# A change to a kernel

A Trainium2 kernel in Tile. Each change is traced through the code before it is run; then its result is given, and at the end why.

## The inputs

From the reference program:

~~~python
D_MODEL = 1024
BATCH = 1
SEQ = 1024
DEPTH = 1
HEAD_DIM = 64
N_FOX_HEADS = 8
N_SB_HEADS = 8
FOX_WIDTH = N_FOX_HEADS * HEAD_DIM
SB_WIDTH = N_SB_HEADS * HEAD_DIM
MIX_WIDTH = FOX_WIDTH + SB_WIDTH
IN_COLS = 3 * FOX_WIDTH + 3 * SB_WIDTH + N_FOX_HEADS
Q_BLOCK = 128
N_MEM = 256
N_MEM_HEADS = 4
MEM_HEAD_DIM = D_MODEL // N_MEM_HEADS
D_FF = ((8 * D_MODEL // 3 + 255) // 256) * 256
CONV_WIDTH = 3
EPS = 1e-6
kernel_name = "hybrid_fox_stickbreak_memxattn_convffn"
_drawn_inputs = setup_inputs
def setup_inputs(seed: int = 0) -> dict:
    key = jax.random.key(seed)
    ks = jax.random.split(key, 24)
    f32 = jnp.float32
    def nrm(k, shape, fan_in):
        return jax.random.normal(k, shape, f32) * (fan_in ** -0.5)
    def gain(k, shape):
        return 1.0 + 0.02 * jax.random.normal(k, shape, f32)
    return {
        "x": jax.random.normal(ks[0], (BATCH, SEQ, D_MODEL), f32),
        "mem": jax.random.normal(ks[1], (BATCH, N_MEM, D_MODEL), f32),
        "attn_norm_g": gain(ks[2], (DEPTH, D_MODEL)),
        "w_in": nrm(ks[3], (DEPTH, D_MODEL, IN_COLS), D_MODEL),
        "b_forget": jnp.linspace(1.0, 6.0, N_FOX_HEADS, dtype=f32)[None, :]
                    + 0.1 * jax.random.normal(ks[4], (DEPTH, N_FOX_HEADS), f32),
        "fox_out_g": gain(ks[5], (DEPTH, FOX_WIDTH)),
        "sb_out_g": gain(ks[6], (DEPTH, SB_WIDTH)),
        "w_out": nrm(ks[7], (DEPTH, MIX_WIDTH, D_MODEL), MIX_WIDTH),
        "xattn_norm_g": gain(ks[8], (DEPTH, D_MODEL)),
        "mem_norm_g": gain(ks[9], (DEPTH, D_MODEL)),
        "w_mq": nrm(ks[10], (DEPTH, D_MODEL, D_MODEL), D_MODEL),
        "w_mkv": nrm(ks[11], (DEPTH, D_MODEL, 2 * D_MODEL), D_MODEL),
        "w_mo": nrm(ks[12], (DEPTH, D_MODEL, D_MODEL), D_MODEL),
        "ffn_norm_g": gain(ks[13], (DEPTH, D_MODEL)),
        "w_up": nrm(ks[14], (DEPTH, D_MODEL, 2 * D_FF), D_MODEL),
        "conv_w": nrm(ks[15], (DEPTH, CONV_WIDTH, 2 * D_FF), CONV_WIDTH),
        "conv_b": 0.02 * jax.random.normal(ks[16], (DEPTH, 2 * D_FF), f32),
        "w_down": nrm(ks[17], (DEPTH, D_FF, D_MODEL), D_FF),
        "final_norm_g": gain(ks[18], (D_MODEL,)),
    }
def setup_inputs(seed=0):
    import zlib
    import numpy as np
    out = dict(_drawn_inputs(seed))
    spreads = {}
    factors = {'attn_norm_g': 2.669,
     'fox_out_g': 5.226,
     'sb_out_g': 5.088,
     'xattn_norm_g': 8.0,
     'mem_norm_g': 8.0,
     'ffn_norm_g': 4.772,
     'conv_b': 4.984,
     'final_norm_g': 2.903}
    for name, (base, spread) in spreads.items():
        noise = np.random.default_rng([zlib.crc32(name.encode()), seed]).standard_normal(out[name].shape)
        drawn = base * np.exp(spread * noise) if base else spread * noise
        out[name] = __import__('jax').numpy.asarray(drawn.astype(out[name].dtype))
    for name, factor in factors.items():
        out[name] = (out[name] * factor).astype(out[name].dtype)
    return out
~~~

## The kernel

This version passes the check below.

~~~python
from contextlib import ExitStack
import concourse.bass as bass
import concourse.tile as tile
from concourse import mybir
from concourse._compat import with_exitstack
from concourse.masks import make_identity
F32 = mybir.dt.float32
F32R = mybir.dt.float32r
BF16 = mybir.dt.bfloat16
AF = mybir.ActivationFunctionType
ALU = mybir.AluOpType
AX = mybir.AxisListType
PSUM = bass.MemoryType.PSUM
DRAM = bass.MemoryType.DRAM
P = 128
D = 1024
KC = D // P
S = 1024
TB = S // P
NMEM = 256
FF = 2816
NFB = FF // P
HD = 64
STAGE = 99
NEG = -1.0e30
EPS = 1.0e-6
KINDS = ("s", "f")
FF_GROUPS = [2] * 11
C_ATTN = 0
C_OUTG = 8
C_XATTN = 16
C_MEM = 24
C_FFN = 32
C_CW = 40
C_CB = C_CW + 3 * 2 * NFB
NPCOL = C_CB + 2 * NFB
@with_exitstack
def hybrid_block(ctx, tc, x, mem, w, wf, pcol, bfg, fing, out):
    nc = tc.nc
    V, A, G, T = nc.vector, nc.scalar, nc.gpsimd, nc.tensor
    const = ctx.enter_context(tc.tile_pool(name="const", bufs=1))
    small = ctx.enter_context(tc.tile_pool(name="small", bufs=4))
    dram = ctx.enter_context(tc.tile_pool(name="dram", bufs=1, space=DRAM))
    x1_d = dram.tile([S, D], F32, name="x1_d")
    mT_d = dram.tile([P, 4096], F32R, name="mT_d")
    mix_d = [[dram.tile([P, S], F32R, name=f"mix_d{a}_{kc}") for kc in range(KC)] for a in range(2)]
    negc_d = dram.tile([8, S], F32, name="negc_d")
    ident = const.tile([P, P], F32, name="ident")
    make_identity(nc, ident)
    identb = const.tile([P, P], BF16, name="identb")
    V.tensor_copy(identb, ident)
    mask_f = const.tile([P, P], BF16, name="mask_f")
    mask_s = const.tile([P, P], BF16, name="mask_s")
    ones = const.tile([P, 1], F32, name="ones")
    V.memset(ones, 1.0)
    mhalf = const.tile([P, 8], F32, name="mhalf")
    V.memset(mhalf, -0.5)
    pc = const.tile([P, NPCOL], F32, name="pc")
    bf = const.tile([8, 1], F32, name="bf")
    wfh = const.tile([P, KC, 8], F32R, name="wfh")
    wfl = const.tile([P, KC, 8], F32R, name="wfl")
    def col(c):
        return pc[:, c:c + 1]
    A.preload_act_table_set("natural_log_exp_and_others")
    def rsqrt_mean(dst, ss, n, cnt):
        V.tensor_scalar(out=dst[:, :n], in0=ss[:, :n], scalar1=1.0 / cnt, scalar2=EPS,
                        op0=ALU.mult, op1=ALU.add)
        G.tensor_tensor(dst[:, :n], dst[:, :n], mhalf[:, :n], op=ALU.pow)
    def make_w(rp, wp):
        def get(i):
            hi = wp.tile([P, 1024], F32R, tag="whi", name=f"whi{i}")
            lo = wp.tile([P, 1024], F32R, tag="wlo", name=f"wlo{i}")
            for c in (slice(0, 512), slice(512, 1024)):
                raw = rp.tile([P, 512], F32, tag="wraw", name=f"wraw{i}", bufs=3)
                nc.sync.dma_start(raw, w[i, :, c])
                G.tensor_scalar(out=hi[:, c], in0=raw, scalar1=1.0, scalar2=0.0, op0=ALU.mult, op1=ALU.add)
                V.tensor_tensor(lo[:, c], raw, hi[:, c].bitcast(F32), op=ALU.subtract)
            return hi, lo
        return get
    def mm3(o, lt, rt, start, stop):
        T.matmul(o, lt[0], rt[0], start=start, stop=False)
        T.matmul(o, lt[0], rt[1], start=False, stop=False)
        T.matmul(o, lt[1], rt[0], start=False, stop=stop)
    def split(hi, lo, ps, scale):
        if isinstance(scale, float):
            A.activation(hi, ps, AF.Copy, scale=scale)
        else:
            A.activation(hi, ps, AF.Identity, scale=scale)
        V.scalar_tensor_tensor(out=lo, in0=ps, scalar=scale, in1=hi.bitcast(F32),
                               op0=ALU.mult, op1=ALU.subtract)
    def norm_half(src_tiles, gcol, hi, lo, pst, wk, n=4, tags=(("T", 2),), xtag="xn"):
        ss = small.tile([P, 4], F32, tag="ss", name="ss")
        rs = small.tile([P, 4], F32, tag="rs", name="rs")
        xn = []
        for j in range(n):
            xs = src_tiles[j]
            t = wk.tile([P, D], F32, tag=xtag, name="xn")
            A.activation(t, xs, AF.Square, accum_out=ss[:, j:j + 1])
            rsqrt_mean(rs[:, j:j + 1], ss[:, j:j + 1], 1, D)
            V.tensor_scalar(out=t, in0=xs, scalar1=rs[:, j:j + 1], scalar2=None, op0=ALU.mult)
            xn.append(t)
        for kc in range(KC):
            tg, nb = tags[kc % len(tags)]
            pt = pst.tile([P, 512], F32, tag=tg, name="ptn", bufs=nb)
            for j in range(n):
                T.transpose(pt[:, j * P:(j + 1) * P], xn[j][:, kc * P:(kc + 1) * P], ident)
            split(hi[kc], lo[kc], pt[:, :n * P], col(gcol + kc))
    ti = 0
    wp = ctx.enter_context(tc.tile_pool(name="wp", bufs=2, reuse_waits="tile"))
    getw = make_w(wp, wp)
    slot_pool = {}
    ta = ctx.enter_context(tc.tile_pool(name="ta", bufs=1, reuse_waits="tile"))
    tb_ = ctx.enter_context(tc.tile_pool(name="tb", bufs=1, side="right", reuse_waits="tile"))
    slot_pool.update({0: ta, 3: ta, 1: tb_, 2: tb_})
    def slot(k, nm, kc=KC):
        t = slot_pool[k].tile([P, 4096], F32R, tag=f"t{k}", name=nm)
        return t.rearrange("p (k c) -> p k c", k=kc)
    qkp = {"s": ctx.enter_context(tc.tile_pool(name="qks", bufs=2, reuse_waits="tile"))}
    vp = ctx.enter_context(tc.tile_pool(name="vp", bufs=3, reuse_waits="tile"))
    def slot_list(k, nm, kc=KC):
        t = slot(k, nm, kc)
        return [t[:, i, :] for i in range(kc)]
    def half(k, l, nm):
        return slot_list(k, nm + "h"), slot_list(l, nm + "l")
    def eight(nm, n):
        t = [qkp["s"].tile([P, 1024], F32R, tag=g, name=f"{nm}_{g}{i}", bufs=b)
             for g, b, i in (("q", 2, 0), ("q", 2, 1), ("k1", 2, 0), ("k1", 2, 1), ("k2", 1, 0))]
        v5 = vp.tile([P, 2, 1024], F32R, tag="v", name=nm + "_v0")
        v7 = vp.tile([P, 2, 1024], F32R, tag="v", name=nm + "_v1")
        t += [v5[:, 0, :], v5[:, 1, :], v7[:, 0, :]]
        w_ = 4096 // n
        t = [x_[:, c:c + w_] for x_ in t for c in range(0, 1024, w_)]
        return t[:n], t[n:]
    att = ExitStack()
    ps = att.enter_context(tc.tile_pool(name="ps", bufs=2, space=PSUM, reuse_waits="tile"))
    hT = [half(0, 1, "h1_0"), half(2, 3, "h1_1")]
    with tc.tile_pool(name="nx", bufs=4, side="right", reuse_waits="tile") as nx:
        for th in range(2):
            xt = []
            for j in range(4):
                t = nx.tile([P, D], F32, tag="xin", name="xin")
                nc.sync.dma_start(t, x[(4 * th + j) * P:(4 * th + j + 1) * P, :])
                xt.append(t)
            if th == 0:
                nc.scalar.dma_start(pc, pcol)
                nc.scalar.dma_start(bf, bfg)
            norm_half(xt, C_ATTN, hT[th][0], hT[th][1], ps, nx, tags=(("T", 2), ("S", 3)))
        xt = []
        for j in range(2):
            t = nx.tile([P, D], F32, tag="xin", name="mrow")
            nc.sync.dma_start(t, mem[j * P:(j + 1) * P, :])
            xt.append(t)
        mT_ = nx.tile([P, KC, 512], F32R, name="mT0", bufs=1)
        norm_half(xt, C_MEM, *[[mT_[:, kc, a * NMEM:(a + 1) * NMEM] for kc in range(KC)] for a in range(2)], ps, nx, n=2, tags=(("T", 2), ("S", 3)))
        nc.sync.dma_start(mT_d.bitcast(F32), mT_.rearrange("p k c -> p (k c)").bitcast(F32))
        zb = nx.tile([P, P], F32, name="zb", bufs=1)
        V.memset(zb, 0.0)
        G.affine_select(out=mask_f, in_=zb, compare_op=ALU.is_ge, fill=NEG, base=0,
                        pattern=[[-1, P]], channel_multiplier=1)
        G.affine_select(out=mask_s, in_=zb, compare_op=ALU.is_ge, fill=NEG, base=-1,
                        pattern=[[-1, P]], channel_multiplier=1)
        wfr = nx.tile([P, KC, 8], F32, name="wfr", bufs=1)
        nc.scalar.dma_start(wfr, wf)
        A.activation(wfh, wfr, AF.Copy)
        V.tensor_tensor(wfl, wfr, wfh.bitcast(F32), op=ALU.subtract)
    qkp["f"] = att.enter_context(tc.tile_pool(name="qkf", bufs=2, reuse_waits="tile"))
    pp = att.enter_context(tc.tile_pool(name="pp", bufs=1, reuse_waits="tile"))
    sw = att.enter_context(tc.tile_pool(name="sw", bufs=2, reuse_waits="tile"))
    def forget():
        fz = sw.tile([8, S], F32, tag="aw", name="fz")
        fe = sw.tile([8, S], F32, tag="aw", name="fe")
        fc = pp.tile([8, S], F32, tag="p7", name="fc")
        for th in range(2):
            pf = ps.tile([P, 512], F32, tag="P", name="pf")
            for kc in range(KC):
                mm3(pf[:8, :], (wfh[:, kc, :], wfl[:, kc, :]),
                    (hT[th][0][kc], hT[th][1][kc]), kc == 0, kc == KC - 1)
            A.activation(fz[:, th * 512:(th + 1) * 512], pf[:8, :], AF.Identity, bias=bf)
        A.activation(fe, fz, AF.Abs)
        A.activation(fe, fe, AF.Exp, scale=-1.0)
        A.activation(fe, fe, AF.Ln, bias=1.0)
        V.tensor_scalar(out=fz, in0=fz, scalar1=-1.0, scalar2=0.0, op0=ALU.mult, op1=ALU.max)
        V.tensor_tensor_scan(out=fc, data0=fz, data1=fe, initial=0.0, op0=ALU.add, op1=ALU.add)
        nc.sync.dma_start(negc_d, fc)
    def load_v(pr):
        nonlocal ti
        w2 = [getw(ti), getw(ti + 1)]
        ti += 2
        vt = [vp.tile([P, TB, 2, 2 * HD], F32R, tag="v", name=f"v{pr}{a}") for a in range(2)]
        for tb in range(TB):
            pv = ps.tile([P, 512], F32, tag="P", name="pv")
            th, o = tb // 4, (tb % 4) * P
            for kc in range(KC):
                wv = [t.rearrange("p (k c) -> p k c", k=4)[:, kc % 4, :] for t in w2[kc // 4]]
                mm3(pv[:, :256], (hT[th][0][kc][:, o:o + P], hT[th][1][kc][:, o:o + P]),
                    wv, kc == 0, kc == KC - 1)
            p4 = pv[:, :256].rearrange("p (h d) -> p h d", h=4)
            for a in range(2):
                A.activation(vt[a][:, tb, :, :HD], p4[:, 2 * a:2 * a + 2, :], AF.Copy)
                V.tensor_tensor(vt[a][:, tb, :, HD:], p4[:, 2 * a:2 * a + 2, :],
                                vt[a][:, tb, :, :HD].bitcast(F32), op=ALU.subtract)
        return vt
    def load_qk(kind, pr):
        nonlocal ti
        qk, nm = qkp[kind], f"{kind}{pr}"
        qt = [qk.tile([P, S], F32R, tag="q", name=f"q{nm}{a}") for a in range(2)]
        k1 = [qk.tile([P, S], F32R, tag="k1", name=f"k1{nm}{a}") for a in range(2)]
        k2 = qk.tile([P, S], F32R, tag="k2", name=f"k2{nm}", bufs=1)
        r = [slice(0, HD), slice(HD, P)]
        for which in range(2):
            wt = [t.rearrange("p (k c) -> p k c", k=KC) for t in getw(ti)]
            ti += 1
            for th in range(2):
                pq = ps.tile([P, 512], F32, tag="P", name="pq")
                for kc in range(KC):
                    mm3(pq, (wt[0][:, kc, :], wt[1][:, kc, :]),
                        (hT[th][0][kc], hT[th][1][kc]), kc == 0, kc == KC - 1)
                c = slice(th * 512, (th + 1) * 512)
                for a in range(2):
                    if which == 0:
                        split(qt[a][r[a], c], qt[a][r[1 - a], c], pq[r[a], :], 0.125)
                    else:
                        A.activation(k1[a][r[a], c], pq[r[a], :], AF.Copy)
                        V.tensor_tensor(k2[r[a], c], pq[r[a], :], k1[a][r[a], c].bitcast(F32),
                                        op=ALU.subtract)
        for a in range(2):
            nc.scalar.dma_start(k1[a][r[1 - a], :].bitcast(F32), k1[a][r[a], :].bitcast(F32))
        return qt, k1, k2
    def scores(kind, i, a, q, k1, k2):
        w_ = P * (i + 1)
        outp = []
        for c0 in range(0, w_, 512):
            n = min(512, w_ - c0)
            st = ps.tile([P, 512], F32, tag="S", name="st", bufs=3)
            diag = c0 + n == w_
            r_ = slice(a * HD, (a + 1) * HD)
            lq = q[:, i * P:(i + 1) * P]
            T.matmul(st[:, :n], lq, k1[:, c0:c0 + n], start=True, stop=False)
            T.matmul(st[:, :n], lq[r_, :], k2[r_, c0:c0 + n], start=False, stop=not diag)
            if diag:
                T.matmul(st[:, n - P:n], identb, mask_f if kind == "f" else mask_s,
                         start=False, stop=True)
            outp.append((st, c0, n))
        return outp
    def fox_row(i, sts, p, negc):
        w_ = P * (i + 1)
        mx = small.tile([P, 2], F32, tag="mx", name="mx")
        for st, c0, n in sts:
            V.tensor_tensor_reduce(out=p[:, c0:c0 + n], in0=st[:, :n], in1=negc[:, c0:c0 + n],
                                   scale=1.0, scalar=-3.0e38, op0=ALU.add, op1=ALU.max,
                                   accum_out=mx[:, c0 // 512:c0 // 512 + 1])
        nm = small.tile([P, 1], F32, tag="nm", name="nm")
        V.tensor_scalar(out=nm, in0=mx[:, 0:1], scalar1=mx[:, 1:2] if len(sts) == 2 else -3.0e38,
                        scalar2=-1.0, op0=ALU.max, op1=ALU.mult)
        rsum = small.tile([P, 1], F32, tag="rsum", name="rsum")
        A.activation(p[:, :w_], p[:, :w_], AF.Exp, bias=nm, accum_out=rsum)
        V.reciprocal(rsum, rsum)
        G.tensor_scalar(out=p[:, :w_], in0=p[:, :w_], scalar1=rsum, scalar2=0.0,
                        op0=ALU.mult, op1=ALU.add)
    def sb_row(i, sts, p):
        w_ = P * (i + 1)
        p = p[:, :w_]
        a = sw.tile([P, S], F32, tag="aw", name="aw")[:, :w_]
        for st, c0, n in sts:
            A.activation(a[:, c0:c0 + n], st[:, :n], AF.Sigmoid, scale=-1.0)
            A.activation(p[:, c0:c0 + n], st[:, :n], AF.Sigmoid)
        V.tensor_tensor_scan(out=a[:, ::-1], data0=a[:, ::-1], data1=a[:, ::-1],
                             initial=1.0, op0=ALU.mult, op1=ALU.min)
        G.tensor_tensor(p[:, :w_ - 1], p[:, :w_ - 1], a[:, 1:], op=ALU.mult)
    def attend(kind, h, a, vt, hq, qkt, ost):
        q, k1, k2 = qkt[0][a], qkt[1][a], qkt[2]
        if kind == "f":
            negc = sw.tile([P, S], F32, tag="negc", name="negc", bufs=2)
            nc.sync.dma_start(negc, negc_d[h:h + 1, :].broadcast_to([P, S]))
        for g in range(2):
            rows = []
            for i in range(4 * g, 4 * g + 4):
                sts = scores(kind, i, a, q, k1, k2)
                p = pp.tile([P, P * (i + 1)], F32, tag=f"p{i}", name=f"p{i}")
                if kind == "f":
                    fox_row(i, sts, p, negc)
                else:
                    sb_row(i, sts, p)
                rows.append(p)
            po = ps.tile([P, 512], F32, tag="O", name="po", bufs=1)
            nkb = 4 * g + 4
            for kb in range(nkb):
                j0 = max(0, kb - 4 * g)
                pt = ps.tile([P, 512], F32, tag="T", name="pt")
                for j in range(j0, 4):
                    T.transpose(pt[:, j * P:(j + 1) * P], rows[j][:, kb * P:(kb + 1) * P], ident)
                th_ = sw.tile([P, 512], F32R, tag="pth", name="pth")
                tl_ = sw.tile([P, 512], F32R, tag="ptl", name="ptl")
                c = slice(j0 * P, 512)
                A.activation(th_[:, c], pt[:, c], AF.Copy)
                V.tensor_tensor(tl_[:, c], pt[:, c], th_[:, c].bitcast(F32), op=ALU.subtract)
                T.matmul(po[:, c], vt[:, kb, hq, :], th_[:, c], start=kb == 0, stop=False)
                T.matmul(po[:, c], vt[:, kb, hq, :], tl_[:, c], start=False, stop=kb == nkb - 1)
            o = ost[g][a * HD:(a + 1) * HD, :]
            A.activation(o, po[HD:, :], AF.Copy)
            V.tensor_tensor(o, po[:HD, :], o, op=ALU.add)
    rsg = [const.tile([P, TB], F32, name=f"rsg{s}") for s in range(2)]
    def token_rms(s):
        pss = ps.tile([P, 512], F32, tag="O", name="pss", bufs=1)
        for tb in range(TB):
            T.matmul(pss[:, 2 * tb:2 * tb + 1], sqacc["fs"[s]][:, tb * P:(tb + 1) * P], ones,
                     start=True, stop=True)
        V.tensor_copy(rsg[s], pss[:, 0:2 * TB:2])
        rsqrt_mean(rsg[s], rsg[s], TB, 512)
    def load_mixed(s, m, n):
        for kc in range(n):
            for a in range(2):
                nc.sync.dma_start(m[a][kc].bitcast(F32), mix_d[a][4 * s + kc].bitcast(F32))
        return m
    sqacc = {k: sw.tile([P, S], F32, name=f"sqacc{k}", bufs=1) for k in KINDS}
    for pr in range(4):
        vt = load_v(pr)
        for ki, kind in enumerate(KINDS):
            qkt = load_qk(kind, pr)
            if pr == 0 and ki == 0:
                forget()
            if pr == 3 and ki == 1:
                mixF = load_mixed(0, eight("mxf", 4), 3)
            ost = [sw.tile([P, 512], F32, tag="ost", name="ost") for _ in range(2)]
            for a in range(2):
                attend(kind, 2 * pr + a, a, vt[ki], a, qkt, ost)
            kc = pr + (0 if kind == "f" else 4)
            for g in range(2):
                c = slice(g * 512, (g + 1) * 512)
                o = ost[g]
                if pr == 3 and ki == 1:
                    split(mixF[0][3][:, c], mixF[1][3][:, c], o, col(C_OUTG + kc))
                else:
                    mh = sw.tile([P, 512], F32R, tag="pth", name="mh")
                    ml = sw.tile([P, 512], F32R, tag="ptl", name="ml")
                    split(mh, ml, o, col(C_OUTG + kc))
                    nc.sync.dma_start(mix_d[0][kc][:, c].bitcast(F32), mh.bitcast(F32))
                    nc.sync.dma_start(mix_d[1][kc][:, c].bitcast(F32), ml.bitcast(F32))
                acc = sqacc[kind][:, c]
                if pr == 0:
                    A.activation(acc, o, AF.Square)
                else:
                    A.activation(o, o, AF.Square)
                    G.tensor_tensor(acc, acc, o, op=ALU.add)
            if pr == 3:
                token_rms(1 - ki)
    mk_ = slot(1, "mk")
    mv_ = slot(2, "mv", 4)
    mk = [mk_[:, :, a * NMEM:(a + 1) * NMEM] for a in range(2)]
    mv = [mv_[:, 2 * a:2 * a + 2, :] for a in range(2)]
    mT_ = slot(0, "mT")
    mT = [[mT_[:, kc, a * NMEM:(a + 1) * NMEM] for kc in range(KC)] for a in range(2)]
    nc.sync.dma_start(mT_.rearrange("p k c -> p (k c)").bitcast(F32), mT_d.bitcast(F32))
    for c in range(KC):
        wt = [t.rearrange("p (k c) -> p k c", k=KC) for t in getw(ti)]
        ti += 1
        pk = ps.tile([P, 512], F32, tag="P", name="pk")
        for kc in range(KC):
            mm3(pk[:, :NMEM], (wt[0][:, kc, :], wt[1][:, kc, :]), (mT[0][kc], mT[1][kc]),
                kc == 0, kc == KC - 1)
        split(mk[0][:, c, :], mk[1][:, c, :], pk[:, :NMEM], 1.0)
    for nh in range(2):
        pv = [ps.tile([P, 512], F32, tag="P", name="pmv") for _ in range(2)]
        for k2 in range(4):
            wt = [t.rearrange("p (k c) -> p k c", k=2) for t in getw(ti)]
            ti += 1
            for kk in range(2):
                kc = 2 * k2 + kk
                for mb in range(2):
                    mm3(pv[mb], (mT[0][kc][:, mb * P:(mb + 1) * P], mT[1][kc][:, mb * P:(mb + 1) * P]),
                        (wt[0][:, kk, :], wt[1][:, kk, :]), kc == 0, kc == KC - 1)
        for mb in range(2):
            split(mv[0][:, mb, nh * 512:(nh + 1) * 512], mv[1][:, mb, nh * 512:(nh + 1) * 512], pv[mb], 1.0)
    def mixed_out(m, nh, evac):
        nonlocal ti
        wt2 = [[t.rearrange("p (k c) -> p k c", k=2) for t in getw(ti + a)] for a in range(2)]
        ti += 2
        for tb in range(TB):
            pm = ps.tile([P, 512], F32, tag="P", name="pm")
            for kc in range(4):
                wt = wt2[kc // 2]
                mm3(pm, (m[0][kc][:, tb * P:(tb + 1) * P], m[1][kc][:, tb * P:(tb + 1) * P]),
                    (wt[0][:, kc % 2, :], wt[1][:, kc % 2, :]), kc == 0, kc == 3)
            evac(tb, slice(nh * 512, (nh + 1) * 512), pm)
    xs = None
    def evac_s(tb, nsl, pm):
        nonlocal xs
        rows = slice((tb - tb % 2) * P, (tb - tb % 2 + 2) * P)
        if tb % 2 == 0:
            xs = sw.tile([P, D], F32, tag="aw", name="xs").rearrange("p (b c) -> p b c", b=2)
            nc.sync.dma_start(xs, x[rows, nsl].rearrange("(b p) c -> p b c", p=P))
        V.scalar_tensor_tensor(out=xs[:, tb % 2, :], in0=pm, scalar=rsg[1][:, tb:tb + 1], in1=xs[:, tb % 2, :],
                               op0=ALU.mult, op1=ALU.add)
        if tb % 2 == 1:
            nc.sync.dma_start(x1_d[rows, nsl].rearrange("(b p) c -> p b c", p=P), xs)
    mixS = load_mixed(1, (slot_list(3, "mxsh", 4), slot_list(0, "mxsl", 4)), 4)
    for nh in range(2):
        mixed_out(mixS, nh, evac_s)
    att.close()
    x1p = ctx.enter_context(tc.tile_pool(name="x1p", bufs=1, reuse_waits="tile"))
    xr = [x1p.tile([P, D], F32, name=f"xr{tb}") for tb in range(TB)]
    mid = ExitStack()
    wk = mid.enter_context(tc.tile_pool(name="wk", bufs=4, reuse_waits="tile"))
    ps = mid.enter_context(tc.tile_pool(name="ps2", bufs=3, space=PSUM, reuse_waits="tile"))
    wrk = mid.enter_context(tc.tile_pool(name="wrk", bufs=1, reuse_waits="tile"))
    def evac_f(tb, nsl, pm):
        if nsl.start == 0:
            nc.sync.dma_start(xr[tb], x1_d[tb * P:(tb + 1) * P, :])
        V.scalar_tensor_tensor(out=xr[tb][:, nsl], in0=pm, scalar=rsg[0][:, tb:tb + 1], in1=xr[tb][:, nsl],
                               op0=ALU.mult, op1=ALU.add)
    for nh in range(2):
        mixed_out(mixF, nh, evac_f)
    if STAGE == 1:
        for tb in range(TB):
            nc.sync.dma_start(out[tb * P:(tb + 1) * P, :], xr[tb])
        mid.close()
        return
    h2 = [half(3, 0, "h2_0"), eight("h2_1", 8)]
    for th in range(2):
        norm_half(xr[4 * th:4 * th + 4], C_XATTN, h2[th][0], h2[th][1], ps, wk)
    ti0 = ti
    qmp = mid.enter_context(tc.tile_pool(name="qmp", bufs=2, reuse_waits="tile"))
    for th in range(2):
        ti = ti0
        probs = []
        for h in range(4):
            qm = [qmp.tile([P, 2, 512], F32R, tag=f"qm{a}", name=f"qm{a}") for a in range(2)]
            for cc in range(2):
                wt = [t.rearrange("p (k c) -> p k c", k=KC) for t in getw(ti)]
                ti += 1
                pq = ps.tile([P, 512], F32, tag="P", name="pqm", bufs=3)
                for kc in range(KC):
                    mm3(pq, (wt[0][:, kc, :], wt[1][:, kc, :]), (h2[th][0][kc], h2[th][1][kc]),
                        kc == 0, kc == KC - 1)
                split(qm[0][:, cc, :], qm[1][:, cc, :], pq, 0.0625)
            p = wk.tile([P, D], F32, tag="xn", name="pm").rearrange("p (j m) -> p j m", j=4)
            nm = small.tile([P, 4], F32, tag="nmm", name="nmm")
            rsum = small.tile([P, 4], F32, tag="rsm", name="rsm")
            for jp in range(2):
                st = ps.tile([P, 512], F32, tag="S", name="stm", bufs=3)
                st = st.rearrange("p (j m) -> p j m", j=2)
                for jj in range(2):
                    o = (2 * jp + jj) * P
                    for cc in range(2):
                        mm3(st[:, jj, :], (qm[0][:, cc, o:o + P], qm[1][:, cc, o:o + P]),
                            (mk[0][:, 2 * h + cc, :], mk[1][:, 2 * h + cc, :]), cc == 0, cc == 1)
                V.tensor_reduce(out=nm[:, 2 * jp:2 * jp + 2], in_=st, axis=AX.X, op=ALU.max, negate=True)
                for jj in range(2):
                    j = 2 * jp + jj
                    A.activation(p[:, j, :], st[:, jj, :], AF.Exp, bias=nm[:, j:j + 1],
                                 accum_out=rsum[:, j:j + 1])
            V.reciprocal(rsum, rsum)
            for j in range(4):
                G.tensor_scalar(out=p[:, j, :], in0=p[:, j, :], scalar1=rsum[:, j:j + 1], scalar2=0.0,
                                op0=ALU.mult, op1=ALU.add)
            probs.append(p)
        om = half(3, 0, "om0") if th == 0 else eight("om1", 8)
        for h in range(4):
            pth, ptl = [], []
            for mb in range(2):
                pt = ps.tile([P, 512], F32, tag="T", name="ptm", bufs=2)
                for j in range(4):
                    T.transpose(pt[:, j * P:(j + 1) * P],
                                probs[h][:, j, mb * P:(mb + 1) * P], ident)
                a_ = wrk.tile([P, 512], F32R, tag=f"pth{mb}", name="pthm")
                b_ = wrk.tile([P, 512], F32R, tag=f"ptl{mb}", name="ptlm")
                split(a_, b_, pt, 1.0)
                pth.append(a_)
                ptl.append(b_)
            for cc in range(2):
                c = 2 * h + cc
                po = ps.tile([P, 512], F32, tag="P", name="pom", bufs=3)
                for mb in range(2):
                    mm3(po, (mv[0][:, mb, c * P:(c + 1) * P], mv[1][:, mb, c * P:(c + 1) * P]),
                        (pth[mb], ptl[mb]), mb == 0, mb == 1)
                split(om[0][c], om[1][c], po, 1.0)
        for nh in range(2):
            nsl = slice(nh * 512, (nh + 1) * 512)
            for s in range(2):
                wt2 = [[t.rearrange("p (k c) -> p k c", k=2) for t in getw(ti + a)] for a in range(2)]
                ti += 2
                for j in range(4):
                    tb = 4 * th + j
                    pm = ps.tile([P, 512], F32, tag="S", name="pmo", bufs=3)
                    for c4 in range(4):
                        kc = 4 * s + c4
                        wt = wt2[c4 // 2]
                        mm3(pm, (om[0][kc][:, j * P:(j + 1) * P], om[1][kc][:, j * P:(j + 1) * P]),
                            (wt[0][:, c4 % 2, :], wt[1][:, c4 % 2, :]), c4 == 0, c4 == 3)
                    V.tensor_tensor(xr[tb][:, nsl], pm, xr[tb][:, nsl], op=ALU.add)
    if STAGE == 2:
        for tb in range(TB):
            nc.sync.dma_start(out[tb * P:(tb + 1) * P, :], xr[tb])
        mid.close()
        return
    h3 = [half(3, 0, "h3_0"), eight("h3_1", 8)]
    for th in range(2):
        norm_half(xr[4 * th:4 * th + 4], C_FFN, h3[th][0], h3[th][1], ps, wk)
    mid.close()
    ffs = ExitStack()
    ug = ffs.enter_context(tc.tile_pool(name="ug", bufs=2, reuse_waits="tile"))
    yg2 = vp.tile([P, 2, D], F32, tag="v", name="yg2")
    wd = ffs.enter_context(tc.tile_pool(name="wd", bufs=4, reuse_waits="tile"))
    ps = ffs.enter_context(tc.tile_pool(name="ps3", bufs=2, space=PSUM, reuse_waits="tile"))
    getd = make_w(wp, wd)
    def up(cb, y):
        nonlocal ti
        wt = [t.rearrange("p (k c) -> p k c", k=KC) for t in getw(ti)]
        ti += 1
        pu = ps.tile([P, 1024], F32, tag="U", name="pu")
        for th in range(2):
            for kc in range(KC):
                mm3(pu[:, th * 512:(th + 1) * 512], (wt[0][:, kc, :], wt[1][:, kc, :]),
                    (h3[th][0][kc], h3[th][1][kc]), kc == 0, kc == KC - 1)
        A.activation(y, pu, AF.Identity, scale=col(C_CW + 2 * 2 * NFB + cb), bias=col(C_CB + cb))
        V.scalar_tensor_tensor(out=y[:, 1:], in0=pu[:, :1023], scalar=col(C_CW + 2 * NFB + cb),
                               in1=y[:, 1:], op0=ALU.mult, op1=ALU.add)
        V.scalar_tensor_tensor(out=y[:, 2:], in0=pu[:, :1022], scalar=col(C_CW + cb),
                               in1=y[:, 2:], op0=ALU.mult, op1=ALU.add)
        return y
    def final_norm(tb, t, gb):
        ss = small.tile([P, 4], F32, tag="ss", name="ssf")
        rs = small.tile([P, 4], F32, tag="rs", name="rsf")
        A.activation(t, xr[tb], AF.Square, accum_out=ss[:, 0:1])
        rsqrt_mean(rs, ss, 1, D)
        V.scalar_tensor_tensor(out=t, in0=xr[tb], scalar=rs[:, 0:1], in1=gb, op0=ALU.mult, op1=ALU.mult)
        nc.sync.dma_start(out[tb * P:(tb + 1) * P, :], t)
    fb = 0
    for gi, n in enumerate(FF_GROUPS):
        act = []
        aslot = slot(1 + gi % 2, f"act{gi}", 4)
        for c in range(fb, fb + n):
            yg = up(c, yg2[:, c % 2, :])
            yv = up(NFB + c, ug.tile([P, 1024], F32, tag="yv", name="yv"))
            A.activation(yg, yg, AF.Silu)
            V.tensor_tensor(yv, yg, yv, op=ALU.mult)
            ah, al = aslot[:, 2 * (c - fb), :], aslot[:, 2 * (c - fb) + 1, :]
            A.activation(ah, yv, AF.Copy)
            V.tensor_tensor(al, yv, ah.bitcast(F32), op=ALU.subtract)
            act.append((ah, al))
        wts = []
        for c in range(n):
            wts.append(getd(ti))
            ti += 1
        last = gi == len(FF_GROUPS) - 1
        if last:
            fin = slot(1 + (gi + 1) % 2, "fin", 4).bitcast(F32)
            gb = fin[:, 0, :]
            nc.sync.dma_start(gb, fing.broadcast_to([P, D]))
        for tb in range(TB):
            for nh in range(2):
                nsl = slice(nh * 512, (nh + 1) * 512)
                pd = ps.tile([P, 512], F32, tag="D", name="pd", bufs=4)
                for c in range(n):
                    mm3(pd, (act[c][0][:, tb * P:(tb + 1) * P], act[c][1][:, tb * P:(tb + 1) * P]),
                        (wts[c][0][:, nsl], wts[c][1][:, nsl]), c == 0, c == n - 1)
                V.tensor_tensor(xr[tb][:, nsl], pd, xr[tb][:, nsl], op=ALU.add)
            if last:
                final_norm(tb, fin[:, 1 + tb % 3, :], gb)
        fb += n
    ffs.close()
def arrange(inputs):
    import numpy as np
    def lhs(m):
        return m.reshape(-1, P, m.shape[1]).transpose(1, 0, 2).reshape(P, -1)
    def blocks(m, k, c):
        return [lhs(m[i * k * P:(i + 1) * k * P]) for i in range(m.shape[0] // (k * P))]
    w_in = inputs["w_in"][0]
    off = {"f": 0, "s": 1536}
    ch = []
    for pr in range(4):
        cs = [off[k] + pr * P for k in KINDS]
        ch += blocks(np.concatenate([w_in[:, c + 1024:c + 1024 + P] for c in cs], 1), 4, 256)
        for c in cs:
            ch.append(lhs(w_in[:, c:c + P]))
            ch.append(lhs(w_in[:, c + 512:c + 512 + P]))
    def w_out(s):
        m = inputs["w_out"][0][s * 512:(s + 1) * 512]
        return sum([blocks(m[:, nh * 512:(nh + 1) * 512], 2, 512) for nh in range(2)], [])
    kv = inputs["w_mkv"][0]
    ch += [lhs(kv[:, c * P:(c + 1) * P]) for c in range(KC)]
    for nh in range(2):
        ch += blocks(kv[:, D + nh * 512:D + (nh + 1) * 512], 2, 512)
    ch += w_out(1) + w_out(0)
    ch += [lhs(inputs["w_mq"][0][:, c * P:(c + 1) * P]) for c in range(KC)]
    for nh in range(2):
        ch += blocks(inputs["w_mo"][0][:, nh * 512:(nh + 1) * 512], 2, 512)
    up, down = inputs["w_up"][0], inputs["w_down"][0]
    fb = 0
    for n in FF_GROUPS:
        for c in range(fb, fb + n):
            ch.append(lhs(up[:, c * P:(c + 1) * P]))
            ch.append(lhs(up[:, FF + c * P:FF + (c + 1) * P]))
        for c in range(fb, fb + n):
            ch.append(down[c * P:(c + 1) * P])
        fb += n
    cols = [inputs["attn_norm_g"][0], inputs["fox_out_g"][0], inputs["sb_out_g"][0],
            inputs["xattn_norm_g"][0], inputs["mem_norm_g"][0], inputs["ffn_norm_g"][0],
            inputs["conv_w"][0].reshape(-1), inputs["conv_b"][0]]
    return {
        "x": inputs["x"][0],
        "mem": inputs["mem"][0],
        "w": np.stack(ch),
        "wf": lhs(w_in[:, 3072:3080]).reshape(P, KC, 8),
        "pcol": np.concatenate(cols).reshape(-1, P).T,
        "bfg": inputs["b_forget"][0].reshape(8, 1),
        "fing": inputs["final_norm_g"].reshape(1, D),
    }
def kernel(**inputs):
    import numpy as _np
    import concourse.bacc as _bacc
    import concourse.tile as _tile
    from concourse import mybir as _mybir
    from concourse.bass_utils import run_bass_kernel_spmd as _run
    laid = arrange({k: _np.asarray(v) for k, v in inputs.items()})
    nc = _bacc.Bacc("TRN2", target_bir_lowering=False, num_devices=1)
    arrays, args = {}, []
    for name, a in laid.items():
        a = _np.ascontiguousarray(a)
        arrays[f"in_{name}_dram"] = a
        args.append(nc.dram_tensor(f"in_{name}_dram", a.shape, _mybir.dt.from_np(a.dtype), kind="ExternalInput").ap())
    args.append(nc.dram_tensor("out_0_dram", (S, D), _mybir.dt.float32, kind="ExternalOutput").ap())
    with _tile.TileContext(nc) as tc:
        hybrid_block(tc, *args)
    r = _run(nc, [arrays], core_ids=[0])
    return r.results[0]["out_0_dram"].reshape(1, S, D)
~~~

## The check

Each version is built for the chip and then run in the instruction-level simulator with its race detector on. The run must end, and the outputs must be finite and agree with the reference within bounds. A version can fail by a data race, a semaphore race, a deadlock, NaN or inf, wrong values, a read of memory that it has not written, or a refusal by the build. The simulator fills memory that was never written with NaN and refuses most reads of bytes that still belong to an earlier tile. Tile gives a tile its slot at its first write; tiles of one tag take their slots in the order in which the code first writes them, while other ready work may be reordered; a deadlock over slots is found when the kernel is built.

## Change 1, to the kernel above

~~~diff
--- before.py
+++ after.py
@@ -25,7 +25,6 @@
 NEG = -1.0e30
 EPS = 1.0e-6
 KINDS = ("s", "f")
-FF_GROUPS = [2] * 11
 C_ATTN = 0
 C_OUTG = 8
 C_XATTN = 16
@@ -42,6 +41,8 @@
     small = ctx.enter_context(tc.tile_pool(name="small", bufs=4))
     dram = ctx.enter_context(tc.tile_pool(name="dram", bufs=1, space=DRAM))
     x1_d = dram.tile([S, D], F32, name="x1_d")
+    x2_d = dram.tile([S, D], F32, name="x2_d")
+    a_d = [dram.tile([P, S], F32, name=f"a_d{n}") for n in range(NFB)]
     mT_d = dram.tile([P, 4096], F32R, name="mT_d")
     mix_d = [[dram.tile([P, S], F32R, name=f"mix_d{a}_{kc}") for kc in range(KC)] for a in range(2)]
     negc_d = dram.tile([8, S], F32, name="negc_d")
@@ -398,7 +399,7 @@
         mixed_out(mixS, nh, evac_s)
     att.close()
     x1p = ctx.enter_context(tc.tile_pool(name="x1p", bufs=1, reuse_waits="tile"))
-    xr = [x1p.tile([P, D], F32, name=f"xr{tb}") for tb in range(TB)]
+    xr = [x1p.tile([P, D], F32, tag=f"xr{tb}", name=f"xr{tb}") for tb in range(TB)]
     mid = ExitStack()
     wk = mid.enter_context(tc.tile_pool(name="wk", bufs=4, reuse_waits="tile"))
     ps = mid.enter_context(tc.tile_pool(name="ps2", bufs=3, space=PSUM, reuse_waits="tile"))
@@ -493,31 +494,203 @@
             nc.sync.dma_start(out[tb * P:(tb + 1) * P, :], xr[tb])
         mid.close()
         return
-    h3 = [half(3, 0, "h3_0"), eight("h3_1", 8)]
-    for th in range(2):
-        norm_half(xr[4 * th:4 * th + 4], C_FFN, h3[th][0], h3[th][1], ps, wk)
-    mid.close()
-    ffs = ExitStack()
-    ug = ffs.enter_context(tc.tile_pool(name="ug", bufs=2, reuse_waits="tile"))
-    yg2 = vp.tile([P, 2, D], F32, tag="v", name="yg2")
-    wd = ffs.enter_context(tc.tile_pool(name="wd", bufs=4, reuse_waits="tile"))
-    ps = ffs.enter_context(tc.tile_pool(name="ps3", bufs=2, space=PSUM, reuse_waits="tile"))
-    getd = make_w(wp, wd)
-    def up(cb, y):
-        nonlocal ti
-        wt = [t.rearrange("p (k c) -> p k c", k=KC) for t in getw(ti)]
-        ti += 1
-        pu = ps.tile([P, 1024], F32, tag="U", name="pu")
-        for th in range(2):
-            for kc in range(KC):
-                mm3(pu[:, th * 512:(th + 1) * 512], (wt[0][:, kc, :], wt[1][:, kc, :]),
-                    (h3[th][0][kc], h3[th][1][kc]), kc == 0, kc == KC - 1)
-        A.activation(y, pu, AF.Identity, scale=col(C_CW + 2 * 2 * NFB + cb), bias=col(C_CB + cb))
-        V.scalar_tensor_tensor(out=y[:, 1:], in0=pu[:, :1023], scalar=col(C_CW + 2 * NFB + cb),
+    def views(t, n):
+        return [t[:, i * 512:(i + 1) * 512] for i in range(n)]
+    def retile(k, nm, dt=F32):
+        return x1p.tile([P, D], dt, tag=f"xr{k}", name=nm)
+    b11 = views(slot(3, "b11").rearrange("p k c -> p (k c)"), 8)
+    b21 = views(slot(0, "b21").rearrange("p k c -> p (k c)"), 8)
+    def ffn_norm(th):
+        ss = small.tile([P, 4], F32, tag="ss", name="ss")
+        rs = small.tile([P, 4], F32, tag="rs", name="rs")
+        xn = []
+        for j in range(4):
+            xs = xr[4 * th + j]
+            t = wk.tile([P, D], F32, tag="xn", name="xn")
+            A.activation(t, xs, AF.Square, accum_out=ss[:, j:j + 1])
+            rsqrt_mean(rs[:, j:j + 1], ss[:, j:j + 1], 1, D)
+            V.tensor_scalar(out=t, in0=xs, scalar1=rs[:, j:j + 1], scalar2=None, op0=ALU.mult)
+            xn.append(t)
+        return xn
+    def tr(xn, kc):
+        pt = ps.tile([P, 512], F32, tag="T", name="ptn", bufs=2)
+        for j in range(4):
+            T.transpose(pt[:, j * P:(j + 1) * P], xn[j][:, kc * P:(kc + 1) * P], ident)
+        return pt
+    def spill_x2(tb):
+        nc.sync.dma_start(x2_d[tb * P:(tb + 1) * P, :], xr[tb])
+    for tb in range(4):
+        spill_x2(tb)
+    xn = ffn_norm(0)
+    f1 = [retile(k, f"f1{k}") for k in range(4)]
+    f1 = sum([views(t, 2) for t in f1], [])
+    for kc in range(KC):
+        pt = tr(xn, kc)
+        b, k = (b11, b21)[kc // 4], kc % 4
+        A.activation(f1[kc], pt, AF.Identity, scale=col(C_FFN + kc))
+        split(b[k], b[4 + k], pt, col(C_FFN + kc))
+    def pairs(t):
+        return (t[:, :512], t[:, 512:])
+    ops = [{}, {}]
+    s1s = slot(1, "ops").rearrange("p k c -> p (k c)")
+    for e in range(2):
+        ops[e]["a11"] = pairs(wp.tile([P, 1024], F32R, tag="whi", name=f"a11{e}"))
+        ops[e]["a12"] = pairs(wp.tile([P, 1024], F32R, tag="wlo", name=f"a12{e}"))
+    for i in range(4):
+        ops[0][f"s{i + 1}"] = pairs(s1s[:, i * 1024:(i + 1) * 1024])
+    tmp = [wp.tile([P, 512], F32, tag="wraw", name=f"tmp{i}", bufs=3) for i in range(3)]
+    raw0 = [wrk.tile([P, 512], F32, tag=g, name="raw_" + g) for g in ("pth0", "ptl0", "pth1", "ptl1")]
+    up0 = ti
+    def split_op(dst, src, eng):
+        if eng is A:
+            A.activation(dst[0], src, AF.Copy)
+        else:
+            G.tensor_scalar(out=dst[0], in0=src, scalar1=1.0, scalar2=0.0, op0=ALU.mult, op1=ALU.add)
+        V.tensor_tensor(dst[1], src, dst[0].bitcast(F32), op=ALU.subtract)
+    raws = {}
+    def load_gate(n):
+        i = up0 + 2 * n
+        if n < 2:
+            g = raw0[:2] if n == 0 else tmp[:2]
+            for k in range(2):
+                nc.sync.dma_start(g[k], w[i, :, k * 512:(k + 1) * 512])
+        else:
+            t = retile((2 * n) % 3, f"wg{n}")
+            nc.sync.dma_start(t, w[i])
+            g = views(t, 2)
+        raws[n] = g
+    def load_val(n):
+        i = up0 + 2 * n + 1
+        if n == 0:
+            v = raw0[2:]
+            for k in range(2):
+                nc.sync.dma_start(v[k], w[i, :, k * 512:(k + 1) * 512])
+        else:
+            t = retile((2 * n + 1) % 3, f"wv{n}")
+            nc.sync.dma_start(t, w[i])
+            v = views(t, 2)
+        raws[n] = raws[n] + v
+    def prep_gate(n):
+        o = ops[n % 2]
+        split_op(o["a11"], raws[n][0], G)
+        split_op(o["a12"], raws[n][1], G)
+    def prep_sums(n):
+        o = ops[n % 2]
+        r11, r12, r21, r22 = raws[n]
+        m1, m2 = (tmp[2], tmp[2]) if n < 2 else tmp[:2]
+        G.tensor_tensor(m1, r21, r22, op=ALU.add)
+        split_op(o["s1"], m1, A)
+        G.tensor_tensor(m2, m1, r11, op=ALU.subtract)
+        split_op(o["s2"], m2, A)
+        G.tensor_tensor(r21, r11, r21, op=ALU.subtract)
+        split_op(o["s3"], r21, A)
+        G.tensor_tensor(r12, r12, m2, op=ALU.subtract)
+        split_op(o["s4"], r12, A)
+    def prep_a22(n):
+        split_op(ops[n % 2]["a22"], raws[n][3], G)
+    banks = {}
+    def product(n, k, op, bt, tag):
+        o = banks[k] = ps.tile([P, 512], F32, tag=tag, name="up_" + k, bufs=2 if tag == "T" else 3)
+        a = [t.rearrange("p (k c) -> p k c", k=4) for t in ops[n % 2][op]]
+        for kc in range(4):
+            mm3(o, (a[0][:, kc, :], a[1][:, kc, :]), (bt[kc], bt[4 + kc]), kc == 0, kc == 3)
+    load_gate(0)
+    load_val(0)
+    load_gate(1)
+    prep_gate(0)
+    early = []
+    for n in range(2):
+        if n == 1:
+            prep_gate(1)
+        product(n, "p1", "a11", b11, "P")
+        product(n, "p2", "a12", b21, "S")
+        early.append((banks["p1"], banks["p2"]))
+    prep_sums(0)
+    xn = ffn_norm(1)
+    for tb in range(4, TB):
+        spill_x2(tb)
+    t1 = views(slot(2, "t1").rearrange("p k c -> p (k c)"), 8)
+    t2 = sum([views(qmp.tile([P, 2, 512], F32R, tag=f"qm{a}", name=f"t2{a}{i}").rearrange("p k c -> p (k c)"), 2)
+              for a in range(2) for i in range(2)], [])
+    rest = [qkp["s"].tile([P, 1024], F32R, tag=g, name=f"bt_{g}", bufs=b) for g, b in
+            (("q", 2), ("q", 2), ("k1", 2), ("k1", 2), ("k2", 1))]
+    rest = sum([views(t, 2) for t in rest], [])
+    for i in range(3):
+        rest += views(vp.tile([P, 2, 1024], F32R, tag="v", name=f"bt_v{i}").rearrange("p k c -> p (k c)"), 4)
+    b22, t3, t4 = rest[:8], rest[8:16], rest[16:19] + [None] + rest[19:] + [None]
+    tm = [views(retile(4 + i, f"tm{i}"), 2) for i in range(3)]
+    for k in range(4):
+        g1, g2 = col(C_FFN + k), col(C_FFN + 4 + k)
+        f12, f22, w2 = [t[k % 2] for t in tm]
+        p12 = tr(xn, k)
+        p22 = tr(xn, 4 + k)
+        A.activation(f12, p12, AF.Identity, scale=g1)
+        V.scalar_tensor_tensor(out=f1[k], in0=p12, scalar=g1, in1=f1[k], op0=ALU.mult, op1=ALU.subtract)
+        A.activation(f22, p22, AF.Identity, scale=g2)
+        V.scalar_tensor_tensor(out=w2, in0=p22, scalar=g2, in1=f1[k], op0=ALU.mult, op1=ALU.subtract)
+        split(b22[k], b22[4 + k], p22, g2)
+        A.activation(t1[k], f1[k], AF.Copy)
+        V.tensor_tensor(t1[4 + k], f1[k], t1[k].bitcast(F32), op=ALU.subtract)
+        A.activation(t2[k], w2, AF.Copy)
+        V.tensor_tensor(t2[4 + k], w2, t2[k].bitcast(F32), op=ALU.subtract)
+        G.tensor_tensor(f12, f22, f12, op=ALU.subtract)
+        A.activation(t3[k], f12, AF.Copy)
+        G.tensor_tensor(t3[4 + k], f12, t3[k].bitcast(F32), op=ALU.subtract)
+        G.tensor_tensor(w2, f1[4 + k], w2, op=ALU.subtract)
+        if k == 3:
+            e_ = retile(3, "t4x", F32R)
+            t4[3], t4[7] = views(e_, 2)
+        A.activation(t4[k], w2, AF.Copy)
+        G.tensor_tensor(t4[4 + k], w2, t4[k].bitcast(F32), op=ALU.subtract)
+    for o, e in (("a22", 0), ("a22", 1), ("s1", 1), ("s2", 1)):
+        ops[e][o] = pairs(wk.tile([P, 1024], F32R, tag="xn", name=o + str(e)))
+    prep_a22(0)
+    for o, k in (("s3", 0), ("s4", 1)):
+        ops[1][o] = tuple(wrk.tile([P, 512], F32R, tag=f"{g}{k}", name=o + g) for g in ("pth", "ptl"))
+    load_val(1)
+    load_gate(2)
+    cg, cv, yg, yv = [retile(4 + i, nm) for i, nm in enumerate(("cg", "cv", "yg", "yv"))]
+    def conv(y, c, cb):
+        A.activation(y, c, AF.Identity, scale=col(C_CW + 2 * 2 * NFB + cb), bias=col(C_CB + cb))
+        V.scalar_tensor_tensor(out=y[:, 1:], in0=c[:, :1023], scalar=col(C_CW + 2 * NFB + cb),
                                in1=y[:, 1:], op0=ALU.mult, op1=ALU.add)
-        V.scalar_tensor_tensor(out=y[:, 2:], in0=pu[:, :1022], scalar=col(C_CW + cb),
+        V.scalar_tensor_tensor(out=y[:, 2:], in0=c[:, :1022], scalar=col(C_CW + cb),
                                in1=y[:, 2:], op0=ALU.mult, op1=ALU.add)
-        return y
+    for n in range(NFB):
+        if n + 1 < NFB:
+            prep_sums(n + 1)
+            prep_a22(n + 1)
+        if n + 2 < NFB:
+            load_val(n + 2)
+        if n + 3 < NFB:
+            load_gate(n + 3)
+        lo_, hi_ = slice(0, 512), slice(512, 1024)
+        if n < 2:
+            banks["p1"], banks["p2"] = early[n]
+        else:
+            product(n, "p1", "a11", b11, "P")
+            product(n, "p2", "a12", b21, "S")
+        A.activation(cg[:, lo_], banks["p1"], AF.Copy)
+        product(n, "p6", "s2", t2, "P")
+        V.tensor_tensor(cg[:, hi_], banks["p6"], cg[:, lo_], op=ALU.add)
+        V.tensor_tensor(cg[:, lo_], banks["p2"], cg[:, lo_], op=ALU.add)
+        product(n, "p7", "s3", t3, "S")
+        V.tensor_tensor(cv[:, hi_], banks["p7"], cg[:, hi_], op=ALU.add)
+        product(n, "p5", "s1", t1, "T")
+        V.tensor_tensor(cg[:, hi_], banks["p5"], cg[:, hi_], op=ALU.add)
+        product(n, "p4", "a22", t4, "P")
+        V.tensor_tensor(cv[:, lo_], banks["p4"], cv[:, hi_], op=ALU.add)
+        V.tensor_tensor(cv[:, hi_], banks["p5"], cv[:, hi_], op=ALU.add)
+        product(n, "p3", "s4", b22, "S")
+        V.tensor_tensor(cg[:, hi_], banks["p3"], cg[:, hi_], op=ALU.add)
+        conv(yg, cg, n)
+        conv(yv, cv, NFB + n)
+        A.activation(yg, yg, AF.Silu)
+        V.tensor_tensor(yv, yg, yv, op=ALU.mult)
+        nc.sync.dma_start(a_d[n], yv)
+        if n + 2 < NFB:
+            prep_gate(n + 2)
+    ti = up0 + 2 * NFB
     def final_norm(tb, t, gb):
         ss = small.tile([P, 4], F32, tag="ss", name="ssf")
         rs = small.tile([P, 4], F32, tag="rs", name="rsf")
@@ -525,40 +698,51 @@
         rsqrt_mean(rs, ss, 1, D)
         V.scalar_tensor_tensor(out=t, in0=xr[tb], scalar=rs[:, 0:1], in1=gb, op0=ALU.mult, op1=ALU.mult)
         nc.sync.dma_start(out[tb * P:(tb + 1) * P, :], t)
-    fb = 0
-    for gi, n in enumerate(FF_GROUPS):
-        act = []
-        aslot = slot(1 + gi % 2, f"act{gi}", 4)
-        for c in range(fb, fb + n):
-            yg = up(c, yg2[:, c % 2, :])
-            yv = up(NFB + c, ug.tile([P, 1024], F32, tag="yv", name="yv"))
-            A.activation(yg, yg, AF.Silu)
-            V.tensor_tensor(yv, yg, yv, op=ALU.mult)
-            ah, al = aslot[:, 2 * (c - fb), :], aslot[:, 2 * (c - fb) + 1, :]
-            A.activation(ah, yv, AF.Copy)
-            V.tensor_tensor(al, yv, ah.bitcast(F32), op=ALU.subtract)
+    NG = NFB // 2
+    pd_tags = ("T", "T", "S", "P", "S", "P", "S", "P")
+    npd = 0
+    xr = [None] * TB
+    for g in range(NG):
+        last = g == NG - 1
+        at = slot((3, 0)[g % 2], f"act{g}").rearrange("p k c -> p (k c)")
+        wt = slot(1 + g % 2, f"wd{g}").rearrange("p k c -> p (k c)")
+        act, wts = [], []
+        for c in range(2):
+            n = 2 * g + c
+            ah, al = at[:, 2 * c * D:(2 * c + 1) * D], at[:, (2 * c + 1) * D:(2 * c + 2) * D]
+            a_ = wp.tile([P, D], F32, tag=("whi", "wlo")[c], name=f"a{n}")
+            nc.sync.dma_start(a_, a_d[n])
+            A.activation(ah, a_, AF.Copy)
+            V.tensor_tensor(al, a_, ah.bitcast(F32), op=ALU.subtract)
             act.append((ah, al))
-        wts = []
-        for c in range(n):
-            wts.append(getd(ti))
+            wh, wl = wt[:, 2 * c * D:(2 * c + 1) * D], wt[:, (2 * c + 1) * D:(2 * c + 2) * D]
+            for cs in (slice(0, 512), slice(512, 1024)):
+                raw = wp.tile([P, 512], F32, tag="wraw", name=f"wraw{ti}", bufs=3)
+                nc.sync.dma_start(raw, w[ti, :, cs])
+                G.tensor_scalar(out=wh[:, cs], in0=raw, scalar1=1.0, scalar2=0.0, op0=ALU.mult, op1=ALU.add)
+                V.tensor_tensor(wl[:, cs], raw, wh[:, cs].bitcast(F32), op=ALU.subtract)
             ti += 1
-        last = gi == len(FF_GROUPS) - 1
+            wts.append((wh, wl))
         if last:
-            fin = slot(1 + (gi + 1) % 2, "fin", 4).bitcast(F32)
-            gb = fin[:, 0, :]
-            nc.sync.dma_start(gb, fing.broadcast_to([P, D]))
+            fin = [qmp.tile([P, 2, 512], F32, tag=f"qm{a}", name=f"fin{a}{i}").rearrange("p k c -> p (k c)")
+                   for a in range(2) for i in range(2)]
+            nc.sync.dma_start(fin[0], fing.broadcast_to([P, D]))
         for tb in range(TB):
+            if g == 0:
+                xr[tb] = retile(tb, f"x2{tb}")
+                nc.sync.dma_start(xr[tb], x2_d[tb * P:(tb + 1) * P, :])
             for nh in range(2):
                 nsl = slice(nh * 512, (nh + 1) * 512)
-                pd = ps.tile([P, 512], F32, tag="D", name="pd", bufs=4)
-                for c in range(n):
+                tag = pd_tags[npd % 8]
+                npd += 1
+                pd = ps.tile([P, 512], F32, tag=tag, name="pd", bufs=2 if tag == "T" else 3)
+                for c in range(2):
                     mm3(pd, (act[c][0][:, tb * P:(tb + 1) * P], act[c][1][:, tb * P:(tb + 1) * P]),
-                        (wts[c][0][:, nsl], wts[c][1][:, nsl]), c == 0, c == n - 1)
+                        (wts[c][0][:, nsl], wts[c][1][:, nsl]), c == 0, c == 1)
                 V.tensor_tensor(xr[tb][:, nsl], pd, xr[tb][:, nsl], op=ALU.add)
             if last:
-                final_norm(tb, fin[:, 1 + tb % 3, :], gb)
-        fb += n
-    ffs.close()
+                final_norm(tb, fin[1 + tb % 3], fin[0])
+    mid.close()
 def arrange(inputs):
     import numpy as np
     def lhs(m):
@@ -586,14 +770,10 @@
     for nh in range(2):
         ch += blocks(inputs["w_mo"][0][:, nh * 512:(nh + 1) * 512], 2, 512)
     up, down = inputs["w_up"][0], inputs["w_down"][0]
-    fb = 0
-    for n in FF_GROUPS:
-        for c in range(fb, fb + n):
-            ch.append(lhs(up[:, c * P:(c + 1) * P]))
-            ch.append(lhs(up[:, FF + c * P:FF + (c + 1) * P]))
-        for c in range(fb, fb + n):
-            ch.append(down[c * P:(c + 1) * P])
-        fb += n
+    for c in range(NFB):
+        ch.append(lhs(up[:, c * P:(c + 1) * P]))
+        ch.append(lhs(up[:, FF + c * P:FF + (c + 1) * P]))
+    ch += blocks(down, 1, D)
     cols = [inputs["attn_norm_g"][0], inputs["fox_out_g"][0], inputs["sb_out_g"][0],
             inputs["xattn_norm_g"][0], inputs["mem_norm_g"][0], inputs["ffn_norm_g"][0],
             inputs["conv_w"][0].reshape(-1), inputs["conv_b"][0]]
~~~

### Trace

1. The hunks, in order.
- `FF_GROUPS` goes. DRAM tiles `x2_d` and `a_d[0..21]` arrive.
- `xr` gets explicit tags `xr0..xr7` in `x1p`, bufs 1.
- `h3`, `ug`, `yg2`, `wd`, `ps3` and `up` go. `mid` stays open, so `ps2` (T 2, S 3, P 3), `wk`, `wrk` and `qmp` live on.
- New: operands `b11`, `b21` (slots 3, 0), `f1` (xr0-3), `ops` (whi, wlo, slot 1, xn, wrk), `tmp` (wraw), `t1`..`t4`, `b22`, seven products per block, and a conv from SBUF.
- The down projection runs as 11 groups from `a_d`, with slots 3/0 and 1/2. `arrange` reorders `w`.

2. Weight indices. `arrange` now emits 22 (gate, value) pairs and then `blocks(down, 1, D)`, whose `lhs` of 128 rows is those rows. `load_gate(n)` reads `up0 + 2 * n`, and `load_val` one more. `ti = up0 + 2 * NFB` is up0+44, the first down chunk; two per group over 11 groups gives 22. The total of 66 is unchanged.

3. Is the seven-product algebra right? A11, A12 are the gate halves over K, A21, A22 the value halves. Columns 0:512 of a chunk are kc 0..3, which matches `k=4`.
- `prep_sums`: m1 = A21+A22 (s1), m2 = m1−A11 (s2), A11−A21 (s3), A12−m2 (s4). For n<2 m1 and m2 share `tmp[2]`, but s1 is split before the overwrite.
- B side: `f1[k]` = B12−B11 (T1), w2 = B22−T1 (T2), f22−f12 (T3), then `f1[4 + k]` − w2 = B21−T2, which is −T4 in Winograd's naming.
- Output: cg lo = P1; cg hi = P6+P1 = U2; cg lo = P1+P2. cv hi = P7+U2 = U3; cg hi = U2+P5. cv lo = U3 + (B21−T2 product) = U3−P4; cv hi = U3+P5; cg hi adds P3.
These are C11, C12, C21, C22. The sign of T4 and the `ALU.add` at p4 agree.

4. In-place edits of raw weights: does `prep_gate` see the originals? `prep_sums` overwrites r21 and r12. `prep_gate(0)` and `prep_gate(1)` precede `prep_sums(0)`. For n≥2 `prep_gate(n + 2)` ends trip n and `prep_sums` of that block opens trip n+1. r22 is never altered, so `prep_a22` is sound.

5. Raw slots in xr0-2: is a load placed over a live chunk? Before the loop: val1 at 3%3=0, gate2 at 4%3=1. Trip 0: val2 at 2, gate3 at 6%3=0, after `prep_sums(1)` and `prep_a22(1)` finished val1. Trip 1: val3 at 7%3=1, after gate2's last reader `prep_sums(2)`; gate4 at 2, after `prep_a22(2)`. Trip 10: val12 at 25%3=1, where gate11 (22%3=1) is finished by `prep_sums(11)`; gate13 at 26%3=2, where val11 is finished. Trip 19 loads val21 at 43%3=1 and no gate22; trips 20 and 21 load nothing. Every new tile waits only on earlier code.

6. Could `t4x` (xr3) clobber `f1`? f1 tile 3 holds f1[6] and f1[7]. f1[6] is read at k=2, f1[7] at k=3 by `G.tensor_tensor(w2, f1[4 + k], w2...)`, which stands before the first write of `e_`. f1 tiles 0 and 1 are last read in the k loop, before val1 and gate2. Tags 4-6 pass from original xr to `tm` to cg, cv, yg; tag 7 goes to yv. The spills and `ffn_norm(1)` are coded first. Each tenancy ends before the next write.

7. List lengths. `rest` is 5·2 + 3·4 = 22. `b22` takes 8, `t3` 8, and `t4` = 3 + None + 3 + None; indices 3 and 7 are filled at k=3 before use. `t2` is four tiles of two views, 8; `t1` 8. All halves 0..3 and 4..7 are written in the k loop, so `product` reads no unwritten operand.

8. Operand slots held for long. whi and wlo: two each, held by a11/a12 until trip 21; no `getw` call comes in between. wraw: three `tmp` tiles; gate1 occupies tmp[0:2] until `prep_sums(1)`, and `prep_sums(2)` overwrites them one trip later. xn: four for each norm half, then a22 for both parities plus s1, s2 of parity 1. The second `xn` set is last read by `tr` at k=3, and `prep_a22(0)` comes after. wrk: `raw0` is finished by `prep_sums(0)` and `prep_a22(0)`; s3, s4 of parity 1 are first written in `prep_sums(1)`. vp: three tiles against bufs 3, with om1 finished.

9. WAR over parities: trip n calls `prep_sums(n + 1)` into parity (n+1)%2, last read by products of n−1. `prep_gate(n + 2)` follows product n's p1 and p2. Tile's history orders these.

10. PSUM deadlock? P 3 + S 3 + T 2 fills 8 banks, one per tile. Early p1 and p2 for n=0,1 hold two P and two S. Trip 0: p6 takes P's third bank, p7 S's third; p4 needs P, and early p1(0) is released after the copy to cg; p3 needs S, freed after `banks["p2"]` is added. Trip 1's p6 follows the copy of early p1(1). `tr` uses two T while both early pairs wait, and p5 comes after. Each mm3 chain of `product` starts with `kc == 0` in its own bank, so the PSUM page's shared-bank hazard in the Trainium skill does not arise there.

11. Engine legality: every new G operand is SBUF (`f12`, `f22`, `w2`, raws), so the Trainium skill's ban on GpSimd touching PSUM is kept. V instructions read at most one PSUM input. The conv reads cg and writes yg, distinct tiles; y[1:] and y[2:] keep causal taps over 1024 contiguous tokens. The new F32R operands are all written as F32R by A, V or G.

12. Down phase. a_d[n] is written from yv before its read; `x2_d` rows are spilled for all 8 blocks before reloading at g=0. `xr = [None] * TB` is refilled there, and `final_norm` sees the new list. Slots: g=0 uses 3 and 1, g=1 uses 0 and 2; slot 1 is released after trip 20's products, the others after trip 21's. `fin` has four qmp tiles; index 1 + tb%3 stays in 1..3, and reuse waits on the out DMA. T,T,S,P,S,P,S,P uses existing tags and counts.

13. Space: no pool tag gains size; `ug` and `wd` disappear while `mid` merely stays open at its earlier peak. Build space does not grow.

14. Precision: one Winograd level adds a few fp32 roundings, with hi/lo splits kept for every product, so errors should grow modestly; the bound is not printed. The riskiest new access is `t4x` over f1 tile 3, closed by the read of `f1[4 + k]` standing before `A.activation(t4[k], w2, AF.Copy)`. No fault was met; the forecast is a pass.

Verdict before the run: it passes the check (chance of passing: 84 in 100).

### Result

The version passed the check.

## Why change 1 passed

A near version deadlocked:

~~~text
DeadlockException: Deadlock detected!
Tile x27_12839 (needed by I-12840, InstDMACopy from kernel.py::744) is waiting for a slot of tag 'xr7' of pool 'x1p' (bufs=1); all of that tag's slots are held by yv_10021.
Tile act5_13473 (needed by I-13477, InstActivation from kernel.py::726) is waiting for a slot of tag 't0' of pool 'ta' (bufs=1); all of that tag's slots are held by act3_13165.
Tile pd_13207 (needed by I-13208, InstMatmult from kernel.py::82) is waiting for a slot of tag 'S' of pool 'ps2' (bufs=3); all of that tag's slots are held by pd_12841, pd_12995, pd_13149.
[cut]
~~~

From that version to this one (the hunks that bear on the fault; one other is left out):

~~~diff
--- before.py
+++ after.py
@@ -670,31 +666,27 @@
             load_gate(n + 3)
         lo_, hi_ = slice(0, 512), slice(512, 1024)
-        nxt = 2 <= n + 1 < NFB
-        bank(n, "e")
-        product(n, "e", "s1", t1, True)
-        p1 = cg[:, lo_] if n == 0 else tmp[2]
-        A.activation(p1, banks[n, "b"], AF.Copy)
-        product(n, "b", "s2", t2, False)
-        A.activation(cg[:, hi_], banks[n, "b"], AF.Copy)
-        if nxt:
-            bank(n + 1, "b")
-            product(n + 1, "b", "a11", b11, True)
-        product(n, "b", "s3", t3, False)
-        A.activation(cv[:, hi_], banks[n, "b"], AF.Copy)
-        if nxt:
-            bank(n + 1, "a")
-            product(n + 1, "a", "a12", b21, True)
-        V.tensor_tensor(cv[:, hi_], banks[n, "e"], cv[:, hi_], op=ALU.add)
-        V.tensor_tensor(cg[:, lo_], banks[n, "a"], p1, op=ALU.add)
-        product(n, "b", "a22", t4, False)
-        A.activation(cv[:, lo_], banks[n, "b"], AF.Copy)
-        product(n, "e", "s4", b22, False)
-        V.tensor_tensor(cg[:, hi_], banks[n, "e"], cg[:, hi_], op=ALU.add)
+        if n < 2:
+            banks["p1"], banks["p2"] = early[n]
+        else:
+            product(n, "p1", "a11", b11, "P")
+            product(n, "p2", "a12", b21, "S")
+        A.activation(cg[:, lo_], banks["p1"], AF.Copy)
+        product(n, "p6", "s2", t2, "P")
+        V.tensor_tensor(cg[:, hi_], banks["p6"], cg[:, lo_], op=ALU.add)
+        V.tensor_tensor(cg[:, lo_], banks["p2"], cg[:, lo_], op=ALU.add)
+        product(n, "p7", "s3", t3, "S")
+        V.tensor_tensor(cv[:, hi_], banks["p7"], cg[:, hi_], op=ALU.add)
+        product(n, "p5", "s1", t1, "T")
+        V.tensor_tensor(cg[:, hi_], banks["p5"], cg[:, hi_], op=ALU.add)
+        product(n, "p4", "a22", t4, "P")
+        V.tensor_tensor(cv[:, lo_], banks["p4"], cv[:, hi_], op=ALU.add)
+        V.tensor_tensor(cv[:, hi_], banks["p5"], cv[:, hi_], op=ALU.add)
+        product(n, "p3", "s4", b22, "S")
+        V.tensor_tensor(cg[:, hi_], banks["p3"], cg[:, hi_], op=ALU.add)
         conv(yg, cg, n)
         conv(yv, cv, NFB + n)
         A.activation(yg, yg, AF.Silu)
         V.tensor_tensor(yv, yg, yv, op=ALU.mult)
-        if n + 1 < NFB:
-            nc.sync.dma_start(a_d[n], yv)
+        nc.sync.dma_start(a_d[n], yv)
         if n + 2 < NFB:
             prep_gate(n + 2)
@@ -719,9 +711,6 @@
             n = 2 * g + c
             ah, al = at[:, 2 * c * D:(2 * c + 1) * D], at[:, (2 * c + 1) * D:(2 * c + 2) * D]
-            if n + 1 < NFB:
-                a_ = wp.tile([P, D], F32, tag=("whi", "wlo")[c], name=f"a{n}")
-                nc.sync.dma_start(a_, a_d[n])
-            else:
-                a_ = yv
+            a_ = wp.tile([P, D], F32, tag=("whi", "wlo")[c], name=f"a{n}")
+            nc.sync.dma_start(a_, a_d[n])
             A.activation(ah, a_, AF.Copy)
             V.tensor_tensor(al, a_, ah.bitcast(F32), op=ALU.subtract)
~~~

The version holds because a tile tagged `xr7` ends its life before the down projection reloads that tag. `yv` comes from `retile(4 + i, ...)` with i = 3, so it owns the only `xr7` slot (`bufs=1`). Group g = 0 then calls `retile(tb, f"x2{tb}")`, and at tb = 7 `x27` needs that slot. Here every block runs `nc.sync.dma_start(a_d[n], yv)`, n = 21 included, and group 10 reads `a_d[21]` through a `wp` tile. The last reader of `yv` therefore precedes `x27`.

The near version skipped that store for n = 21 and set `a_ = yv` instead, so `yv` was read in g = 10. The message says `x27_12839` waits for `xr7`, held by `yv_10021`. The rest likely follows: at tb = 7 `pd_tags` gives S, then P, so `pd_12841` is likely that S bank, unable to be added into an unloaded `xr[7]`. S fills with three `pd` tiles, act slots queue behind them, and g = 10 never reaches its read.

The deciding rule, a slot held until its last reader, comes from the message together with Tile's slot rule. The rewritten product banks are not what the printed part of the message blames, though it is cut.

The trace in hindsight. Step 12 came nearest, with "a_d[n] is written from yv before its read", but it did not join this to the reload of `xr7`. Step 6 follows that tag only to `yv` and omits `x27`; step 10 tests deadlock over PSUM alone. The real risk was thus closed only in part.

Step 13 is false in "Build space does not grow": the DRAM pool gains `x2_d` at 4 MiB and 22 `a_d` tiles of 512 KiB, 15 MiB in all. The SBUF part of that step stands.

The pass settles the accuracy doubt of step 14, whose bound is not printed, in the simulator only, and the remaining slot orders when the kernel is built. A run on a chip: not run.

To carry over. When a working tile shares a single-buffer tag with a later reload, check that its last reader, including the final loop trip's, comes before that reload in the code.
